# A change to a kernel

A Trainium2 kernel in Tile. Each change is traced through the code before it is run; then its result is given, and at the end why.

## The inputs

From the reference program:

~~~python
D_MODEL = 1024
BATCH = 1
SEQ = 512
DEPTH = 2
DEC_BATCH = 1
DEC_SEQ = 256
PAST_LEN = 128
GRID_W = 64
HEAD_DIM = 64
NA_HEADS = 8
NA_WIDTH = NA_HEADS * HEAD_DIM
NA_WIN_H_MAX = 8
NA_WIN_W = 16
GQA_Q_HEADS = 8
GQA_KV_HEADS = 2
GQA_Q_WIDTH = GQA_Q_HEADS * HEAD_DIM
GQA_KV_WIDTH = GQA_KV_HEADS * HEAD_DIM
ROPE_AXIS_DIM = HEAD_DIM // 2
ROPE_THETA = 10000.0
Q_BLOCK = 128
EPS = 1e-6
IN_SPLITS = (NA_WIDTH, NA_WIDTH, NA_WIDTH, NA_WIDTH,
             GQA_Q_WIDTH, GQA_KV_WIDTH, GQA_KV_WIDTH, GQA_Q_WIDTH,
             D_MODEL, D_MODEL)
D_IN = sum(IN_SPLITS)
kernel_name = "hybrid_natten_gqa_axial_encoder"
_drawn_inputs = setup_inputs
def setup_inputs(seed: int = 0) -> dict:
    key = jax.random.key(seed)
    ks = jax.random.split(key, 16)
    f32 = jnp.float32
    d = D_MODEL
    nrm = lambda k, shape: jax.random.normal(k, shape, dtype=f32)
    return {
        "x_prompt": nrm(ks[0], (BATCH, SEQ, d)),
        "x_sample": nrm(ks[1], (DEC_BATCH, DEC_SEQ, d)),
        "c_prompt": nrm(ks[2], (BATCH, d)),
        "c_sample": nrm(ks[3], (DEC_BATCH, d)),
        "norm_g": 1.0 + 0.02 * nrm(ks[4], (DEPTH, d)),
        "w_ada": nrm(ks[5], (DEPTH, d, 3 * d)) * (0.5 * d ** -0.5),
        "b_ada": 0.01 * nrm(ks[6], (DEPTH, 3 * d)),
        "w_in": nrm(ks[7], (DEPTH, d, D_IN)) * d ** -0.5,
        "b_gate": 0.01 * nrm(ks[8], (DEPTH, 2 * d)),
        "rpb": 0.02 * nrm(ks[9], (DEPTH, NA_HEADS, 2 * NA_WIN_H_MAX - 1, 2 * NA_WIN_W - 1)),
        "q_norm_g": 1.0 + 0.02 * nrm(ks[10], (DEPTH, HEAD_DIM)),
        "k_norm_g": 1.0 + 0.02 * nrm(ks[11], (DEPTH, HEAD_DIM)),
        "w_pa": nrm(ks[12], (DEPTH, NA_WIDTH, d)) * NA_WIDTH ** -0.5,
        "w_pb": nrm(ks[13], (DEPTH, GQA_Q_WIDTH, d)) * GQA_Q_WIDTH ** -0.5,
        "w_out": nrm(ks[14], (DEPTH, d, d)) * d ** -0.5,
        "final_g": 1.0 + 0.02 * nrm(ks[15], (d,)),
    }
def setup_inputs(seed=0):
    import zlib
    import numpy as np
    out = dict(_drawn_inputs(seed))
    spreads = {}
    factors = {'norm_g': 8.0,
     'b_ada': 8.0,
     'b_gate': 8.0,
     'rpb': 8.0,
     'q_norm_g': 8.0,
     'k_norm_g': 8.0,
     'final_g': 2.847}
    for name, (base, spread) in spreads.items():
        noise = np.random.default_rng([zlib.crc32(name.encode()), seed]).standard_normal(out[name].shape)
        drawn = base * np.exp(spread * noise) if base else spread * noise
        out[name] = __import__('jax').numpy.asarray(drawn.astype(out[name].dtype))
    for name, factor in factors.items():
        out[name] = (out[name] * factor).astype(out[name].dtype)
    return out
~~~

## The kernel

This version passes the check below. Parts that the changes do not touch are left out, as marked.

~~~python
from contextlib import ExitStack
import concourse.bass as bass
import concourse.tile as tile
from concourse import mybir
from concourse._compat import with_exitstack
F32 = mybir.dt.float32
F32R = mybir.dt.float32r
BF16 = mybir.dt.bfloat16
I32 = mybir.dt.int32
AF = mybir.ActivationFunctionType
ALU = mybir.AluOpType
AX = mybir.AxisListType
D = 1024
KC = 8
NP = 512
NS = 256
NT = NP + NS
DEPTH = 2
EPS = 1e-6
NGEN = 24
RPB_LEN = 1184
@with_exitstack
def trunk(ctx: ExitStack, tc: tile.TileContext, xT, wst, wad, vec, gain, trig, mask, eye, rpb, yT):
    nc = tc.nc
    A, V, G, T, S = nc.scalar, nc.vector, nc.gpsimd, nc.tensor, nc.sync
    const = ctx.enter_context(tc.tile_pool(name="const", bufs=1))
    hidp = ctx.enter_context(tc.tile_pool(name="hidp", bufs=1))
    wp = ctx.enter_context(tc.tile_pool(name="wp", bufs=2))
    vp = ctx.enter_context(tc.tile_pool(name="vp", bufs=2))
    genp = ctx.enter_context(tc.tile_pool(name="genp", bufs=1))
    ppool = ctx.enter_context(tc.tile_pool(name="ppool", bufs=4))
    ptp = ctx.enter_context(tc.tile_pool(name="ptp", bufs=2))
    up = ctx.enter_context(tc.tile_pool(name="up", bufs=1))
    bmp = ctx.enter_context(tc.tile_pool(name="bmp", bufs=2))
    smp = ctx.enter_context(tc.tile_pool(name="smp", bufs=6))
    drp = ctx.enter_context(tc.tile_pool(name="drp", bufs=1, space=bass.MemoryType.DRAM))
    ps_acc = ctx.enter_context(tc.tile_pool(name="ps_acc", bufs=3, space=bass.MemoryType.PSUM))
    ps_s = ctx.enter_context(tc.tile_pool(name="ps_s", bufs=2, space=bass.MemoryType.PSUM))
    ps_t = ctx.enter_context(tc.tile_pool(name="ps_t", bufs=2, space=bass.MemoryType.PSUM))
    ps_o = ctx.enter_context(tc.tile_pool(name="ps_o", bufs=1, space=bass.MemoryType.PSUM))
    ident = const.tile([128, 128], F32, name="ident")
    ones = const.tile([128, 128], F32, name="ones")
    masks = const.tile([128, 4, 256], BF16, name="masks")
    vecs = const.tile([128, 120], F32, name="vecs")
    cst = const.tile([128, 160], F32R, name="cst")
    csil = const.tile([128, 3, 16], F32, name="csil")
    ada_sc = const.tile([128, 8, 2], F32, name="ada_sc")
    ada_t = {}
    for l in range(DEPTH):
        for k in ("a", "shift", "gate"):
            ada_t[l, k] = const.tile([128, 8, 2], F32, name=f"ada_{k}{l}")
    bgh = const.tile([128, 32], F32, name="bgh")
    def v_c():
        return vecs[:, 0:16]
    def v_ng(l):
        return vecs[:, 16 + 8 * l:24 + 8 * l]
    def v_bada(l, s):
        o = 32 + 24 * l + 8 * s
        return vecs[:, o:o + 8]
    v_fg = vecs[:, 112:120]
    def pitch(ap):
        return ap.ap[0]
    def mm(out, lhsT, rhs, start, stop):
        T.matmul(out=out, lhsT=lhsT, rhs=rhs, start=start, stop=stop, skip_group_check=True)
    free = [f"g{i}" for i in range(NGEN)]
    owner = {}
    def galloc(shape, dtype, name):
        tag = free.pop(0)
        t = genp.tile(shape, dtype, tag=tag, name=name)
        owner[id(t)] = (tag, t)
        return t
    def gfree(t):
        tag, _ = owner.pop(id(t))
        free.append(tag)
# ... lines 75 to 81 left out
    srate = [0.5]
    def defer(k, fn):
        later.setdefault(step_no[0] + k, []).append(fn)
    def run_later():
        for fn in later.pop(step_no[0], []):
            fn()
    def slot_one():
        for fn in slots.pop(0):
            fn()
    def step(fn):
        fn()
        step_no[0] += 1
        run_later()
        if slots:
            credit[0] += rate[0]
            while credit[0] >= 1.0 and slots:
                credit[0] -= 1.0
                slot_one()
        else:
            credit[0] = 0.0
        if side:
            scredit[0] += srate[0]
            while scredit[0] >= 1.0 and side:
                scredit[0] -= 1.0
                side_one()
        else:
            scredit[0] = 0.0
    def side_one():
        for fn in side.pop(0):
            fn()
    def flush_later():
        while later:
            step_no[0] += 1
            run_later()
# ... lines 116 to 119 left out
    def w_load(upto):
        while loaded[0] < min(upto, n_half):
            i = loaded[0]
            r = wp.tile([128, 1024], F32, tag="raw", name="raw")
            S.dma_start(out=r, in_=wst[i])
            raws[i] = r
            loaded[0] += 1
# ... lines 127 to 129 left out
    def plan_chunk(name, nh):
        chunk_of[name] = (pos[0], nh)
        for k in range(nh):
            splits.append((name, k))
        pos[0] += nh
    done_split = [0]
    def split_one():
# ... lines 137 to 141 left out
        if k == 0:
            wts[name] = (
                wp.tile([128, 8, 256], F32R, tag="whi", name="whi"),
                wp.tile([128, 8, 256], F32R, tag="wlo", name="wlo"),
# ... lines 146 to 151 left out
        V.tensor_sub(out=lo[:, 4 * k:4 * k + 4, :], in0=rv, in1=h.bitcast(F32))
        done_split[0] += 1
        w_load(i + 3)
    def need_split(name):
        a, n = chunk_of[name]
        while done_split[0] < a + n:
            split_one()
    def ahead(name, at):
        a, n = chunk_of[name]
        nxt = a + n
        if done_split[0] <= nxt + 1 and done_split[0] >= nxt and nxt < len(splits):
            nm = splits[nxt][0]
            nn = chunk_of[nm][1]
            if done_split[0] < nxt + nn:
                split_one()
    hid = {}
    def make_hid(l, xs):
        rb = rms_bc(xs)
        pend = []
        for k in range(KC):
            x = xs[k]
            hi = hidp.tile([128, NT], F32R, tag=f"hh{k}", name=f"hh{k}")
            lo = hidp.tile([128, NT], F32R, tag=f"hl{k}", name=f"hl{k}")
# ... lines 175 to 186 left out
    def hid_lo(l, k, t1, hi, lo):
        for g, (o, n) in enumerate(((0, NP), (NP, NS))):
            V.scalar_tensor_tensor(
                out=lo[:, o:o + n], in0=t1[:, o:o + n], scalar=ada_t[l, "shift"][:, k, g:g + 1],
                in1=hi[:, o:o + n].bitcast(F32), op0=ALU.add, op1=ALU.subtract)
        gfree(t1)
    sq_state = {}
    def sumsq_add(k, x):
        if k == 0:
            a = galloc([128, NT], F32, "ssq")
            sq_state["a"] = a
            A.activation(out=a, in_=x, func=AF.Square)
        else:
            q = galloc([128, NT], F32, "sq")
            A.activation(out=q, in_=x, func=AF.Square)
            V.tensor_add(out=sq_state["a"], in0=sq_state["a"], in1=q)
            gfree(q)
    def newton(x, n):
        y = smp.tile([128, n], F32, tag=f"ny{n}", name="ny", bufs=1)
        a = smp.tile([128, n], F32, tag=f"na{n}", name="na", bufs=1)
        V.tensor_scalar(out=y.bitcast(I32), in0=x.bitcast(I32), scalar1=1, scalar2=None,
                        op0=ALU.logical_shift_right)
        V.tensor_scalar(out=y.bitcast(I32), in0=y.bitcast(I32), scalar1=-1, scalar2=0x5F3759DF,
                        op0=ALU.mult, op1=ALU.add)
        for _ in range(3):
            V.scalar_tensor_tensor(out=a, in0=y, scalar=-0.5, in1=y, op0=ALU.mult, op1=ALU.mult)
            V.tensor_mul(out=a, in0=a, in1=x)
            V.scalar_tensor_tensor(out=y, in0=a, scalar=1.5, in1=y, op0=ALU.add, op1=ALU.mult)
        return y
    fill = []
    def filler(n):
        for _ in range(n):
            if fill:
                for fn in fill.pop(0):
                    fn()
    def rms_bc(xs):
        acc = sq_state.pop("a")
        filler(3)
        ps = ps_t.tile([128, 6], F32, tag="t", name="ssps")
# ... lines 226 to 228 left out
        ms = smp.tile([128, 6], F32, tag="ms", name="ms")
        V.tensor_scalar(out=ms, in0=ps, scalar1=1.0 / D, scalar2=EPS, op0=ALU.mult, op1=ALU.add)
# ... lines 231 to 233 left out
        rb = [ps_s.tile([128, NP], F32, tag="s", name="rbp"), ps_s.tile([128, NS], F32, tag="s", name="rbs")]
        V.tensor_mul(out=dg, in0=ident.unsqueeze(1).to_broadcast([128, 6, 128]),
                     in1=r.unsqueeze(2).to_broadcast([128, 6, 128]))
# ... lines 237 to 246 left out
        dst = ada_t[l, key]
# ... lines 248 to 257 left out
        V.tensor_add(out=ada_sc, in0=src, in1=b)
# ... lines 259 to 263 left out
    def ada_rows(l, sec, i, acc, n):
        rows = smp.tile([4, 256], F32, tag="rows", name="rows", bufs=1)
        A.activation(out=rows[0:n, :], in_=acc[0:n, :], func=AF.Copy)
        return rows
    def ada_col(l, sec, i, rows, n):
        if i == 0:
            ada_cols[l, sec] = (const.tile([128, 8, 4], F32, tag="adacols", name="adacols", bufs=2), n)
        cols = ada_cols[l, sec][0]
        pt = ps_t.tile([128, 2, 4], F32, tag="t", name="adat")
        for m in range(2):
            T.transpose(pt[:, m, 0:n], rows[0:n, 128 * m:128 * m + 128], ident[0:n, 0:n])
        V.tensor_copy(out=cols[:, 2 * i:2 * i + 2, 0:n], in_=pt[:, :, 0:n])
        if i == 3:
            ada_fin(l, sec)
    def ada_slots(l, sec, split, alloc, free_, ahead_):
# ... lines 279 to 283 left out
        def load(k):
            raw[k] = alloc("raw", [128, 2, 256], F32)
            S.dma_start(out=raw[k], in_=wad[l, sec, k])
        def cut(k):
            h = alloc("hi", [128, 2, 256], F32R)
            lo = alloc("lo", [128, 2, 256], F32R)
            A.activation(out=h, in_=raw[k], func=AF.Copy)
            V.tensor_sub(out=lo, in0=raw[k], in1=h.bitcast(F32))
            free_(raw.pop(k))
            hl[k] = (h, lo)
        def mul(k):
            i, q = divmod(k, 4)
            if q == 0:
                cell[i] = ps_o.tile([128, 256], F32, tag="o", name="adap")
# ... lines 298 to 311 left out
        def rows_(i):
            cell[i, "r"] = ada_rows(l, sec, i, cell.pop(i), n)
        def col_(i):
            ada_col(l, sec, i, cell.pop((i, "r")), n)
# ... lines 316 to 324 left out
    def pool_alloc(kind, shape, dtype):
        if kind == "raw":
            return ppool.tile(shape, dtype, tag="p", name="adaraw")
        return ptp.tile(shape, dtype, tag="pth" if kind == "hi" else "ptl", name="adasplit")
    def gen_alloc(kind, shape, dtype):
        return galloc(shape, dtype, "ada" + kind)
    def token_chunk(name, evac, kouter=False):
        need_split(name)
        hi, lo = wts.pop(name)
        def mms(out, i, k, st):
            hh, hl = hid[k]
            sl = slice(128 * i, 128 * i + 128)
            mm(out, hh[:, sl], hi[:, k, :], st, False)
            mm(out, hh[:, sl], lo[:, k, :], False, False)
            mm(out, hl[:, sl], hi[:, k, :], False, k == KC - 1)
        if kouter:
            accs = [ps_acc.tile([128, 2, 256], F32, tag="acc", name="acct") for _ in range(3)]
            for k in range(KC):
                def f(k=k):
                    for i in range(6):
                        mms(accs[i // 2][:, i % 2, :], i, k, k == 0 and i % 2 == 0)
                    if k in (2, 4):
                        ahead(name, k)
                step(f)
            for b in range(3):
                evac(b, accs[b])
            return
        cur = {}
        for b in range(3):
            for j in range(4):
                def f(b=b, j=j):
                    if j == 0:
                        cur[b] = ps_acc.tile([128, 2, 256], F32, tag="acc", name="acct")
                    i = 2 * b + j // 2
                    for k in range(4 * (j % 2), 4 * (j % 2) + 4):
                        mms(cur[b][:, j // 2, :], i, k, k == 0 and j == 0)
                    if j == 3:
                        evac(b, cur[b])
                    if b == 0 and j == 2 or b == 1 and j == 1:
                        ahead(name, j)
                step(f)
    def feat_chunk(name, src, nk, evac, ksteps=2):
        need_split(name)
        hi, lo = wts.pop(name)
        cur = {}
        per = ksteps
        def mms(out, m, g, k, st):
            xh, xl = src[k]
            sl = slice(0, NP) if g == 0 else slice(NP, NT)
            ms = slice(128 * m, 128 * m + 128)
            mm(out, hi[:, k, ms], xh[:, sl], st, False)
            mm(out, hi[:, k, ms], xl[:, sl], False, False)
            mm(out, lo[:, k, ms], xh[:, sl], False, k == nk - 1)
        cnt = [0]
        for g in range(2):
            for m in range(2):
                kk = per * (1 + g)
                for k0 in range(0, nk, kk):
                    def f(g=g, m=m, k0=k0, kk=kk):
                        if k0 == 0:
                            if g == 0:
                                cur[m, 0] = ps_acc.tile([128, NP], F32, tag="acc", name="accp")
                            elif m == 0:
                                s_ = ps_acc.tile([128, 2, NS], F32, tag="acc", name="accs")
                                cur[0, 1] = s_[:, 0, :]
                                cur[1, 1] = s_[:, 1, :]
                        for k in range(k0, k0 + kk):
                            mms(cur[m, g], m, g, k, k == 0 and (g == 0 or m == 0))
                        if k0 + kk == nk:
                            if g == 0:
                                evac(m, 0, cur[m, 0])
                            elif m == 1:
                                evac(0, 1, cur[0, 1])
                                evac(1, 1, cur[1, 1])
                        cnt[0] += 1
                        if cnt[0] in (3, 6):
                            ahead(name, k0)
                    step(f)
    RNG = ((0, NP), (NP, NS))
    def evac_v(v4, b, acc):
        tiles = slice(2 * b, 2 * b + 2)
        vv = v4[:, tiles].rearrange("p t (r e) (u d) -> p (t r) (e u) d", e=2, u=2)
        base = v4[:, tiles]
        off = base.offset
        pp = pitch(base)
        hi_o = bass.AP(base.tensor, off, [pp, [256, 4], [192, 2], [1, 64]])
        lo_o = bass.AP(base.tensor, off + 64, [pp, [256, 4], [64, 2], [1, 64]])
        src = acc.rearrange("p t (r e d) -> p (t r) e d", e=2, d=64)
        A.activation(out=hi_o, in_=src, func=AF.Copy)
        V.tensor_sub(out=lo_o, in0=src, in1=hi_o.bitcast(F32))
    def evac_q(Q, hp, src, sl, fold=False, scale=0.125):
        p0 = 64 * hp
        p1 = 64 - p0
# ... lines 418 to 423 left out
        for s, a, b in pieces:
# ... lines 425 to 429 left out
            V.scalar_tensor_tensor(out=lo, in0=s, scalar=scale, in1=h.bitcast(F32), op0=ALU.mult, op1=ALU.subtract)
    def evac_k(Kh, Kl, hp, src, sl):
        p0 = 64 * hp
        p1 = 64 - p0
        h = Kh[p0:p0 + 64, sl]
        A.activation(out=h, in_=src[p0:p0 + 64], func=AF.Copy)
        A.activation(out=Kh[p1:p1 + 64, sl], in_=src[p0:p0 + 64], func=AF.Copy)
        V.tensor_sub(out=Kl[p0:p0 + 64, sl], in0=src[p0:p0 + 64], in1=h.bitcast(F32))
        V.tensor_sub(out=Kl[p1:p1 + 64, sl], in0=src[p0:p0 + 64], in1=h.bitcast(F32))
    def evac_o(dst, hp, op, o, n):
        p0 = 64 * hp
        p1 = 64 - p0
        tmp = smp.tile([128, NP], F32, tag="otmp", name="otmp", bufs=1)
        A.activation(out=tmp[p0:p0 + 64, 0:n], in_=op[p1:p1 + 64, 0:n], func=AF.Copy, scale=0.5)
        V.scalar_tensor_tensor(out=dst[p0:p0 + 64, o:o + n], in0=op[p0:p0 + 64, 0:n], scalar=0.5,
                               in1=tmp[p0:p0 + 64, 0:n], op0=ALU.mult, op1=ALU.add)
    def evac_pt(t):
        h = ptp.tile([128, 2, 256], F32R, tag="pth", name="pth")
        lo = ptp.tile([128, 2, 256], F32R, tag="ptl", name="ptl")
        A.activation(out=h, in_=t, func=AF.Copy)
        V.tensor_sub(out=lo, in0=t, in1=h.bitcast(F32))
        return h, lo
    def bm_build(l, h):
        U = up.tile([128, 1184], F32, tag="u", name="u")
# ... lines 454 to 456 left out
        bm = bmp.tile([128, 4, 256], F32, tag="bm", name="bm")
        pp = pitch(U)
        def pv(kc0, nk):
            return bass.AP(U.tensor, U.offset + 472 - 15 * kc0, [pp, [-15, nk], [-1, 8]])
        def sv(kk0, nk):
            return bass.AP(U.tensor, U.offset + 474 + 708 - 15 * kk0, [pp, [-15, nk], [-1, 4]])
        def add(o, mk, u, r):
            G.tensor_tensor(out=o.rearrange("p (c r) -> p c r", r=r), in0=u,
                            in1=mk.rearrange("p (c r) -> p c r", r=r), op=ALU.add)
# ... lines 466 to 473 left out
    def na_slots(l, h, base, Q, Kh, Kl, v4, dst, on_done, first):
        st = {}
        hp = h % 2
        hi4 = h % 4
        def at(k, fn):
            while len(slots_abs) <= base + k:
                slots_abs.append([])
            slots_abs[base + k].append(fn)
        def qk(i):
            if i >= 4:
                c = NP + 128 * (i - 4)
                return Q[:, c:c + 128], [K[:, NP:NT] for K in (Kh, Kl)]
            if i == 0:
                ks = [bass.AP(K.tensor, K.offset, [pitch(K), [384, 2], [1, 128]]) for K in (Kh, Kl)]
                return Q[:, 0:128], ks
            return Q[:, 128 * i:128 * i + 128], [K[:, 128 * (i - 1):128 * (i - 1) + 256] for K in (Kh, Kl)]
        def scores(u):
            sp = ps_s.tile([128, 2, 256], F32, tag="s", name="sp")
            for j in range(2):
                q, ks = qk(2 * u + j)
                mm(sp[:, j, :], q, ks[0], j == 0, False)
                mm(sp[:, j, :], q, ks[1], False, True)
            P = ppool.tile([128, 2, 256], F32, tag="p", name="p")
            ss = smp.tile([128, 8], F32, tag="ss", name="ss")
            bm = st["bm"]
            for j in range(2):
                bi = (1, 0, 0, 0, 2, 3)[2 * u + j]
                V.tensor_tensor_reduce(out=P[:, j, :], in0=sp[:, j, :], in1=bm[:, bi, :], scale=-1.0,
                                       scalar=3e38, op0=ALU.add, op1=ALU.min, accum_out=ss[:, j:j + 1])
            st["p", u] = (P, ss)
        def exps(u):
            P, ss = st["p", u]
            for j in range(2):
                A.activation(out=P[:, j, :], in_=P[:, j, :], func=AF.Exp, scale=-1.0,
                             bias=ss[:, j:j + 1], accum_out=ss[:, 2 + j:3 + j])
        def norm(u):
            P, ss = st["p", u]
            V.reciprocal(out=ss[:, 4:6], in_=ss[:, 2:4])
            for j in range(2):
                V.tensor_scalar(out=P[:, j, :], in0=P[:, j, :], scalar1=ss[:, 4 + j:5 + j], scalar2=None,
                                op0=ALU.mult)
        def p_of(i, b):
            return st["p", i // 2][0][:, i % 2, 128 * b:128 * b + 128]
        def trans(w):
            t = ps_t.tile([128, 2, 256], F32, tag="t", name="tp")
            if w == 2:
                for b in range(2):
                    for j in range(2):
                        T.transpose(t[:, b, 128 * j:128 * j + 128], p_of(4 + j, b), ident)
            else:
                for q in range(2):
                    blk = 2 * w + q
                    if blk in (0, 3):
                        src = p_of(0, 0 if blk == 0 else 1)
                        o = t[:, q, :]
                        T.transpose(bass.AP(o.tensor, o.offset, [pitch(o), [192, 2], [1, 64]]), src, ident)
                        T.transpose(t[:, q, 64:192], p_of(1 if blk == 0 else 3, 0 if blk == 0 else 1), ident)
                    else:
                        T.transpose(t[:, q, 0:128], p_of(blk, 1), ident)
                        T.transpose(t[:, q, 128:256], p_of(blk + 1, 0), ident)
            st["t", w] = t
        def ev(w):
            st["pt", w] = evac_pt(st.pop(("t", w)))
        def pv_p():
            o = ps_o.tile([128, NP], F32, tag="o", name="op")
            n = 0
            for blk in (0, 3, 1, 2):
                c = (0, 64, 192, 256)[blk]
                for pt in st["pt", blk // 2]:
                    mm(o[:, c:c + 256], v4[:, blk, hi4, :], pt[:, blk % 2, :], n == 0, n == 7)
                    n += 1
            st["o"] = o
        def pv_s():
            o = ps_o.tile([128, NP], F32, tag="o", name="os")
            n = 0
            for b in range(2):
                for pt in st["pt", 2]:
                    mm(o[:, 0:256], v4[:, 4 + b, hi4, :], pt[:, b, :], n == 0, n == 3)
                    n += 1
            st["o"] = o
        def pre():
            if first:
                st["bm"] = bm_build(l, h)
            else:
                st["bm"] = bms.pop((l, h))
            if h < 7:
                bms[l, h + 1] = bm_build(l, h + 1)
        at(0, pre)
        for u in range(3):
            at(u, lambda u=u: scores(u))
            at(u + 1, lambda u=u: exps(u))
            at(u + 2, lambda u=u: norm(u))
        at(4, lambda: trans(0))
        at(5, lambda: ev(0))
        at(5, lambda: trans(1))
        at(6, lambda: ev(1))
        at(7, pv_p)
        at(8, lambda: evac_o(dst, hp, st.pop("o"), 0, NP))
        at(8, lambda: trans(2))
        at(9, lambda: ev(2))
        at(10, pv_s)
        at(11, lambda: evac_o(dst, hp, st.pop("o"), NP, NS))
        at(3, on_done)
    def gqa_slots(base, h, Q, Kh, Kl, vg, dst, on_done):
        st = {}
        hp = h % 2
        vi = 2 * (h // 4) + hp
        def at(k, fn):
            while len(slots_abs) <= base + k:
                slots_abs.append([])
            slots_abs[base + k].append(fn)
        def scores(i):
            sp = ps_s.tile([128, 512], F32, tag="s", name="gsp")
            ss = smp.tile([128, 8], F32, tag="ss", name="gss")
            if i < 4:
                q = Q[:, 128 * i:128 * i + 128]
                mm(sp, q, Kh[:, 0:NP], True, False)
                mm(sp, q, Kl[:, 0:NP], False, True)
                V.tensor_reduce(out=ss[:, 0:1], in_=sp, axis=AX.X, op=ALU.max, negate=True)
            else:
                for j in range(2):
                    c = NP + 128 * j
                    mm(sp[:, 256 * j:256 * j + 256], Q[:, c:c + 128], Kh[:, NP:NT], j == 0, False)
                    mm(sp[:, 256 * j:256 * j + 256], Q[:, c:c + 128], Kl[:, NP:NT], False, True)
                V.tensor_reduce(out=ss[:, 0:2], in_=sp.rearrange("p (a b) -> p a b", a=2), axis=AX.X,
                                op=ALU.max, negate=True)
            st["s", i] = (sp, ss)
        def exps(i):
            sp, ss = st["s", i]
            P = ppool.tile([128, 512], F32, tag="p", name="gp")
            if i < 4:
                A.activation(out=P, in_=sp, func=AF.Exp, bias=ss[:, 0:1], accum_out=ss[:, 2:3])
            else:
                for j in range(2):
                    A.activation(out=P[:, 256 * j:256 * j + 256], in_=sp[:, 256 * j:256 * j + 256], func=AF.Exp,
                                 bias=ss[:, j:j + 1], accum_out=ss[:, 2 + j:3 + j])
            st["p", i] = P
        def norm(i):
            _, ss = st.pop(("s", i))
            P = st["p", i]
            n = 1 if i < 4 else 2
            w = 512 // n
            V.reciprocal(out=ss[:, 4:4 + n], in_=ss[:, 2:2 + n])
            for j in range(n):
                V.tensor_scalar(out=P[:, w * j:w * j + w], in0=P[:, w * j:w * j + w],
                                scalar1=ss[:, 4 + j:5 + j], scalar2=None, op0=ALU.mult)
        def trans(half, w):
            t = ps_t.tile([128, 2, 256], F32, tag="t", name="gtp")
            for q in range(2):
                for j in range(2):
                    if half < 2:
                        b = 2 * w + q
                        src = st["p", 2 * half + j][:, 128 * b:128 * b + 128]
                    else:
                        src = st["p", 4][:, 256 * j + 128 * q:256 * j + 128 * q + 128]
                    T.transpose(t[:, q, 128 * j:128 * j + 128], src, ident)
            st["t", half, w] = t
        def ev(half, w):
            st["pt", half, w] = evac_pt(st.pop(("t", half, w)))
        def pv(half):
            o = ps_o.tile([128, NP], F32, tag="o", name="go")
            nb = 4 if half < 2 else 2
            n = 0
            for b in range(nb):
                for pt in st["pt", half, b // 2]:
                    mm(o[:, 0:256], vg[:, (b if half < 2 else 4 + b), vi, :], pt[:, b % 2, :], n == 0, n == 2 * nb - 1)
                    n += 1
            st["o", half] = o
        def ov(half):
            evac_o(dst, hp, st.pop(("o", half)), 256 * half, 256)
        for i, k in enumerate((0, 1, 2, 3, 8)):
            at(k, lambda i=i: scores(i))
            at(k + 1, lambda i=i: exps(i))
            at(k + 2, lambda i=i: norm(i))
        at(4, lambda: trans(0, 0))
        at(5, lambda: ev(0, 0))
        at(5, lambda: trans(0, 1))
        at(6, lambda: ev(0, 1))
        at(7, lambda: pv(0))
        at(8, lambda: ov(0))
        at(8, lambda: trans(1, 0))
        at(9, lambda: ev(1, 0))
        at(9, lambda: trans(1, 1))
        at(10, lambda: ev(1, 1))
        at(11, lambda: pv(1))
        at(12, lambda: ov(1))
        at(12, lambda: trans(2, 0))
        at(13, lambda: ev(2, 0))
        at(14, lambda: pv(2))
        at(15, lambda: ov(2))
        at(9, on_done)
    bms = {}
    slots_abs = []
    def push_slots(upto=None):
        n = len(slots_abs) if upto is None else min(upto, len(slots_abs))
        while pushed[0] < n:
            slots.append(slots_abs[pushed[0]])
            pushed[0] += 1
# ... lines 672 to 688 left out
    def nxt(name):
        assert todo.pop(0) == name, name
    with tc.manual_schedule():
# ... lines 692 to 695 left out
        xs_tiles = [vp.tile([128, 4, NT], F32, tag="v", name="x0") for _ in range(2)]
# ... lines 697 to 700 left out
        V.scalar_tensor_tensor(out=u, in0=th, scalar=1.0, in1=v_c(), op0=ALU.add, op1=ALU.mult)
        V.tensor_scalar(out=cs, in0=u, scalar1=0.5, scalar2=None, op0=ALU.mult)
        c4 = cst[:, 0:32].rearrange("p (k f) -> p k f", f=4)
        csv = cs.rearrange("p (k g) -> p k g", g=2)
        V.tensor_copy(out=c4[:, :, 0:2], in_=csv)
        V.tensor_sub(out=c4[:, :, 2:4], in0=csv, in1=c4[:, :, 0:2].bitcast(F32))
        V.tensor_scalar(out=bgh, in0=vecs[:, 80:112], scalar1=0.5, scalar2=None, op0=ALU.mult)
# ... lines 708 to 726 left out
        for l in range(DEPTH):
# ... lines 728 to 733 left out
            def va(i, kouter):
                nxt(("va", l, i))
                cell = {}
                def evv(b, acc):
                    if not cell:
                        cell[0] = vp.tile([128, 6, 4, 128], F32R, tag="v", name="v4")
                    evac_v(cell[0], b, acc)
                token_chunk(("va", l, i), evv, kouter)
                v4s[i] = cell[0]
# ... lines 743 to 748 left out
            for p in range(4):
# ... lines 750 to 752 left out
                Kls = [galloc([128, NT], F32R, "Kl") for _ in range(2)]
                def evp(m, g, ps, Qs=Qs, Khs=Khs, Kls=Kls):
                    o, n = RNG[g]
                    for hp in range(2):
                        if m == 0:
                            evac_q(Qs[hp], hp, ps, slice(o, o + n), fold=g == 0)
                        else:
                            evac_k(Khs[hp], Kls[hp], hp, ps, slice(o, o + n))
                feat_chunk(("pair", l, p), hid, KC, evp)
                oa[p] = galloc([128, NT], F32, "oa")
                for hp in range(2):
                    h = 2 * p + hp
                    def dn(hp=hp, Qs=Qs, Khs=Khs, Kls=Kls):
                        gfree(Qs[hp])
                        gfree(Khs[hp])
                        gfree(Kls[hp])
                    na_slots(l, h, slot_base, Qs[hp], Khs[hp], Kls[hp], v4s[h // 4], oa[p], dn, h == 0)
                    slot_base += 8
                push_slots(slot_base)
            gn = galloc([128, 4, 64], F32, "gn")
            S.dma_start(out=gn, in_=gain[l].unsqueeze(0).to_broadcast([128, 4, 64]))
            tr = galloc([128, 6, 2, 64], F32, "tr")
# ... lines 775 to 784 left out
            GQ = [None] * 8
            GK = []
            def rope_evac(nh, tab, cell, b, acc):
                w = 64 * nh
                src = acc[:, :, 0:w].rearrange("p t (h d) -> p t h d", d=64)
                if not cell:
                    cell["r"] = [galloc([128, 3, 256], F32, "rr") for _ in range(2 if nh == 4 else 1)]
                    cell["ss"] = smp.tile([128, 6, nh], F32, tag=f"qss{nh}", name="qss", bufs=2)
# ... lines 793 to 826 left out
            def qb(i):
                nxt(("qb", l, i))
                cell = {}
                token_chunk(("qb", l, i), lambda b, acc: rope_evac(4, tabs[0], cell, b, acc))
                def fin():
                    cell["o"] = rope_finish(4, cell)
                def tr_(pr):
                    Qs = [galloc([128, NT], F32R, "GQ") for _ in range(2)]
                    o = cell["o"]
                    for g, (c, n) in enumerate(RNG):
                        t = ps_t.tile([128, n], F32, tag="t", name="qt")
                        for j in range(n // 128):
                            T.transpose(t[:, 128 * j:128 * j + 128], o[4 * g + j][:, 128 * pr:128 * pr + 128], ident)
                        for hp in range(2):
                            evac_q(Qs[hp], hp, t, slice(c, c + n))
                    for hp in range(2):
                        GQ[4 * i + 2 * pr + hp] = Qs[hp]
                    if pr == 1:
                        for t_ in cell["r"]:
                            gfree(t_)
                defer(2, fin)
                defer(4, lambda: tr_(0))
                defer(6, lambda: tr_(1))
            qb(0)
            qb(1)
            nxt(("kvb", l))
            cell = {}
            vg = vp.tile([128, 6, 4, 128], F32R, tag="v", name="vg")
            GK = []
            def kv_evac(b, acc):
                rope_evac(2, tabs[1], cell, b, acc)
                base = vg[:, 2 * b:2 * b + 2]
                pp = pitch(base)
                src = acc[:, :, 128:256].rearrange("p t (k d) -> p t k d", d=64)
                for e in range(2):
                    hi = bass.AP(base.tensor, base.offset + 192 * e, [pp, [512, 2], [256, 2], [1, 64]])
                    lo = bass.AP(base.tensor, base.offset + 64 + 64 * e, [pp, [512, 2], [256, 2], [1, 64]])
                    A.activation(out=hi, in_=src, func=AF.Copy)
                    V.tensor_sub(out=lo, in0=src, in1=hi.bitcast(F32))
            token_chunk(("kvb", l), kv_evac)
            def kfin():
                cell["o"] = rope_finish(2, cell)
            def ktr():
                o = cell["o"]
                GK.extend([[galloc([128, NT], F32R, "GK") for _ in range(2)] for _ in range(2)])
                for g, (c, n) in enumerate(RNG):
                    t = ps_t.tile([128, n], F32, tag="t", name="kt")
                    for j in range(n // 128):
                        T.transpose(t[:, 128 * j:128 * j + 128], o[4 * g + j], ident)
                    for hp in range(2):
                        evac_k(GK[hp][0], GK[hp][1], hp, t, slice(c, c + n))
                for t_ in cell["r"]:
                    gfree(t_)
                for t_ in tabs:
                    gfree(t_)
            defer(1, kfin)
            defer(2, ktr)
            push_slots()
            oaz = {}
            def zev(m, o, zt, chunk, ps, g):
                c, n = RNG[g]
                sl = slice(c, c + n)
                k = 2 * chunk + m
                src = o[k]
                if g == 0:
                    zt[m] = galloc([128, NT], F32, "zt")
                z = zt[m]
                A.activation(out=z[:, sl], in_=ps, func=AF.Tanh, scale=0.5)
                V.scalar_tensor_tensor(out=z[:, sl], in0=z[:, sl], scalar=1.0, in1=ps, op0=ALU.add, op1=ALU.mult)
                if g == 1:
                    def fin():
                        hi = galloc([128, NT], F32R, "zh")
                        lo = galloc([128, NT], F32R, "zl")
                        G.tensor_mul(out=z, in0=z, in1=src)
                        gfree(src)
                        o.pop(k)
                        A.activation(out=hi, in_=z, func=AF.Copy)
                        V.tensor_sub(out=lo, in0=z, in1=hi.bitcast(F32))
                        gfree(z)
                        oaz[k] = (hi, lo)
                    defer(1 + 2 * m, fin)
            def zchunk(kind, o, need):
                for i in range(2):
                    nxt((kind, l, i))
                    zt = {}
                    feat_chunk((kind, l, i), hid, KC, lambda m, g, ps: zev(m, o, zt, i, ps, g))
                flush_later()
            while slots and len(slots_abs) - pushed[0] + len(slots) > 0 and slots:
                slot_one()
            zchunk("za", oa, None)
# ... lines 917 to 922 left out
                    def alloc_ob(pr=pr):
                        ob[pr] = galloc([128, NT], F32, "ob")
# ... lines 925 to 927 left out
                def gdn(h=h):
                    gfree(GQ[h])
                    if h % 4 == 3:
                        gfree(GK[h // 4][0])
                        gfree(GK[h // 4][1])
                class Lazy:
                    def __init__(self, pr):
                        self.pr = pr
                    def __getitem__(self, ix):
                        return ob[self.pr][ix]
# ... lines 938 to 942 left out
            for br, (gk, pk) in enumerate((("ga", "pa"), ("gb", "pb"))):
                if br == 1:
# ... lines 945 to 949 left out
                    if l + 1 < DEPTH:
                        for s_ in (1, 0):
                            side.extend(ada_slots(l + 1, s_, True, pool_alloc, lambda t: None, 3))
                        srate[0] = len(side) / 100.0
                for i in range(4):
                    nxt((gk, l, i))
                    ths = {}
                    def gev(m, g, ps):
                        c, n = RNG[g]
                        bc = 16 * l + 8 * br + 2 * i + m
                        if g == 0:
                            ths[m] = galloc([128, NT], F32, "th")
                        A.activation(out=ths[m][:, c:c + n], in_=ps, func=AF.Tanh, scale=0.5,
                                     bias=bgh[:, bc:bc + 1])
                    feat_chunk((gk, l, i), hid, KC, gev)
                    nxt((pk, l, i))
                    def yev(m, g, ps):
                        c, n = RNG[g]
                        k = 2 * i + m
                        t = ths[m]
                        V.scalar_tensor_tensor(out=t[:, c:c + n], in0=t[:, c:c + n], scalar=1.0, in1=ps,
                                               op0=ALU.add, op1=ALU.mult)
                        if g == 1:
                            if br == 0:
                                mrg[k] = t
                            else:
                                def fin():
                                    a = mrg.pop(k)
                                    G.tensor_add(out=t, in0=t, in1=a)
                                    gfree(a)
                                    if k >= 6:
                                        hi = hidp.tile([128, NT], F32R, tag=f"hh{k}", name="mh")
                                        lo = hidp.tile([128, NT], F32R, tag=f"hl{k}", name="ml")
                                    else:
                                        hi = galloc([128, NT], F32R, "mh")
                                        lo = galloc([128, NT], F32R, "ml")
                                    A.activation(out=hi, in_=t, func=AF.Copy)
                                    V.tensor_sub(out=lo, in0=t, in1=hi.bitcast(F32))
                                    gfree(t)
                                    merged[k] = (hi, lo)
                                defer(1 + m, fin)
                    feat_chunk((pk, l, i), oaz, 4, yev)
                if br == 1:
                    flush_later()
                for hi, lo in oaz.values():
                    gfree(hi)
                    gfree(lo)
            xn_tiles = [vp.tile([128, 4, NT], F32, tag="v", name="xn") for _ in range(2)]
            xn = [xn_tiles[k // 4][:, k % 4, :] for k in range(KC)]
            xdn = drp.tile([D, NT], F32, name=f"xd{l}")
            xsrc = xT if l == 0 else xd
            res = {}
            def ld(k):
                if k < KC:
                    res[k] = galloc([128, NT], F32, "res")
                    S.dma_start(out=res[k], in_=xsrc[128 * k:128 * k + 128, :])
            ld(0)
            ld(1)
            for i in range(4):
                nxt(("wo", l, i))
                def wev(m, g, ps):
                    c, n = RNG[g]
                    k = 2 * i + m
                    V.scalar_tensor_tensor(out=xn[k][:, c:c + n], in0=ps, scalar=ada_t[l, "gate"][:, k, g:g + 1],
                                           in1=res[k][:, c:c + n], op0=ALU.mult, op1=ALU.add)
                    if g == 1:
                        gfree(res.pop(k))
                        sumsq_add(k, xn[k])
                        if l + 1 < DEPTH:
                            S.dma_start(out=xdn[128 * k:128 * k + 128, :], in_=xn[k])
                        ld(k + 2)
                feat_chunk(("wo", l, i), merged, KC, wev)
            for k, (hi, lo) in merged.items():
                if k < 6:
                    gfree(hi)
                    gfree(lo)
# ... lines 1026 to 1041 left out
def _layout(inputs):
# ... lines 1043 to 1046 left out
    def to_T(x, rows):
        cols = x.shape[0] // rows
        return x.reshape(rows, cols, D).transpose(1, 0, 2).reshape(rows * cols, D).T
# ... lines 1050 to 1054 left out
    def halves(w):
        k = w.shape[0] // 512
        return [w[512 * i:512 * i + 512].reshape(4, 128, 256).transpose(1, 0, 2).reshape(128, 1024) for i in range(k)]
    def hperm(w):
        n = w.shape[1] // 64
        return w.reshape(w.shape[0], n, 64)[:, :, perm].reshape(w.shape[0], n * 64)
    def cols(w, sl, i, n=256):
        return w[:, sl][:, n * i:n * i + n]
    st = []
# ... lines 1064 to 1086 left out
    def col(v):
        return v.reshape(-1, 128).T
# ... lines 1089 to 1105 left out
    NEG = -1e30
# ... lines 1107 to 1127 left out
_INS = ["xT", "wst", "wad", "vec", "gain", "trig", "mask", "eye", "rpb"]
def kernel(**inputs):
# ... lines 1130 to 1134 left out
    args = [
        nc.dram_tensor(f"in_{n}", arrays[n].shape, mybir.dt.from_np(arrays[n].dtype), kind="ExternalInput").ap()
        for n in _INS
    ]
    args.append(nc.dram_tensor("out_y", (D, NT), F32, kind="ExternalOutput").ap())
# ... lines 1140 to 1143 left out
    def back(t, rows):
        cols = t.shape[1] // rows
        return np.ascontiguousarray(t.T.reshape(cols, rows, D).transpose(1, 0, 2).reshape(1, rows * cols, D))
    return back(y[:, :NP], 8), back(y[:, NP:], 4)
~~~

## The check

Each version is built for the chip and then run in the instruction-level simulator with its race detector on. The run must end, and the outputs must be finite and agree with the reference within bounds. A version can fail by a data race, a semaphore race, a deadlock, NaN or inf, wrong values, a read of memory that it has not written, or a refusal by the build. The simulator fills memory that was never written with NaN and refuses most reads of bytes that still belong to an earlier tile. Tile gives a tile its slot at its first write; tiles of one tag take their slots in the order in which the code first writes them, while other ready work may be reordered; a deadlock over slots is found when the kernel is built.

## Change 1, to the kernel above

~~~diff
--- before.py
+++ after.py
@@ -343,11 +343,11 @@
                 def f(k=k):
                     for i in range(6):
                         mms(accs[i // 2][:, i % 2, :], i, k, k == 0 and i % 2 == 0)
+                        if k == KC - 1 and i % 2 == 1:
+                            evac(i // 2, accs[i // 2])
                     if k in (2, 4):
                         ahead(name, k)
                 step(f)
-            for b in range(3):
-                evac(b, accs[b])
             return
         cur = {}
         for b in range(3):
@@ -359,7 +359,7 @@
                     for k in range(4 * (j % 2), 4 * (j % 2) + 4):
                         mms(cur[b][:, j // 2, :], i, k, k == 0 and j == 0)
                     if j == 3:
-                        evac(b, cur[b])
+                        defer(2, lambda: evac(b, cur[b]))
                     if b == 0 and j == 2 or b == 1 and j == 1:
                         ahead(name, j)
                 step(f)
@@ -392,10 +392,10 @@
                             mms(cur[m, g], m, g, k, k == 0 and (g == 0 or m == 0))
                         if k0 + kk == nk:
                             if g == 0:
-                                evac(m, 0, cur[m, 0])
+                                defer(2, lambda: evac(m, 0, cur[m, 0]))
                             elif m == 1:
-                                evac(0, 1, cur[0, 1])
-                                evac(1, 1, cur[1, 1])
+                                defer(2, lambda: evac(0, 1, cur[0, 1]))
+                                defer(2, lambda: evac(1, 1, cur[1, 1]))
                         cnt[0] += 1
                         if cnt[0] in (3, 6):
                             ahead(name, k0)
@@ -493,6 +493,9 @@
                 q, ks = qk(2 * u + j)
                 mm(sp[:, j, :], q, ks[0], j == 0, False)
                 mm(sp[:, j, :], q, ks[1], False, True)
+            st["s", u] = sp
+        def bias_max(u):
+            sp = st.pop(("s", u))
             P = ppool.tile([128, 2, 256], F32, tag="p", name="p")
             ss = smp.tile([128, 8], F32, tag="ss", name="ss")
             bm = st["bm"]
@@ -561,19 +564,20 @@
         at(0, pre)
         for u in range(3):
             at(u, lambda u=u: scores(u))
-            at(u + 1, lambda u=u: exps(u))
-            at(u + 2, lambda u=u: norm(u))
-        at(4, lambda: trans(0))
-        at(5, lambda: ev(0))
-        at(5, lambda: trans(1))
-        at(6, lambda: ev(1))
-        at(7, pv_p)
-        at(8, lambda: evac_o(dst, hp, st.pop("o"), 0, NP))
-        at(8, lambda: trans(2))
-        at(9, lambda: ev(2))
-        at(10, pv_s)
-        at(11, lambda: evac_o(dst, hp, st.pop("o"), NP, NS))
+            at(u + 1, lambda u=u: bias_max(u))
+            at(u + 2, lambda u=u: exps(u))
+            at(u + 3, lambda u=u: norm(u))
         at(3, on_done)
+        at(6, lambda: trans(0))
+        at(7, lambda: ev(0))
+        at(7, lambda: trans(1))
+        at(8, lambda: ev(1))
+        at(9, pv_p)
+        at(9, lambda: trans(2))
+        at(10, lambda: evac_o(dst, hp, st.pop("o"), 0, NP))
+        at(10, lambda: ev(2))
+        at(12, pv_s)
+        at(13, lambda: evac_o(dst, hp, st.pop("o"), NP, NS))
     def gqa_slots(base, h, Q, Kh, Kl, vg, dst, on_done):
         st = {}
         hp = h % 2
@@ -584,17 +588,22 @@
             slots_abs[base + k].append(fn)
         def scores(i):
             sp = ps_s.tile([128, 512], F32, tag="s", name="gsp")
-            ss = smp.tile([128, 8], F32, tag="ss", name="gss")
             if i < 4:
                 q = Q[:, 128 * i:128 * i + 128]
                 mm(sp, q, Kh[:, 0:NP], True, False)
                 mm(sp, q, Kl[:, 0:NP], False, True)
-                V.tensor_reduce(out=ss[:, 0:1], in_=sp, axis=AX.X, op=ALU.max, negate=True)
             else:
                 for j in range(2):
                     c = NP + 128 * j
                     mm(sp[:, 256 * j:256 * j + 256], Q[:, c:c + 128], Kh[:, NP:NT], j == 0, False)
                     mm(sp[:, 256 * j:256 * j + 256], Q[:, c:c + 128], Kl[:, NP:NT], False, True)
+            st["s", i] = sp
+        def rowmax(i):
+            sp = st["s", i]
+            ss = smp.tile([128, 8], F32, tag="ss", name="gss")
+            if i < 4:
+                V.tensor_reduce(out=ss[:, 0:1], in_=sp, axis=AX.X, op=ALU.max, negate=True)
+            else:
                 V.tensor_reduce(out=ss[:, 0:2], in_=sp.rearrange("p (a b) -> p a b", a=2), axis=AX.X,
                                 op=ALU.max, negate=True)
             st["s", i] = (sp, ss)
@@ -643,25 +652,26 @@
             evac_o(dst, hp, st.pop(("o", half)), 256 * half, 256)
         for i, k in enumerate((0, 1, 2, 3, 8)):
             at(k, lambda i=i: scores(i))
-            at(k + 1, lambda i=i: exps(i))
-            at(k + 2, lambda i=i: norm(i))
-        at(4, lambda: trans(0, 0))
-        at(5, lambda: ev(0, 0))
-        at(5, lambda: trans(0, 1))
-        at(6, lambda: ev(0, 1))
-        at(7, lambda: pv(0))
-        at(8, lambda: ov(0))
-        at(8, lambda: trans(1, 0))
-        at(9, lambda: ev(1, 0))
-        at(9, lambda: trans(1, 1))
-        at(10, lambda: ev(1, 1))
-        at(11, lambda: pv(1))
-        at(12, lambda: ov(1))
-        at(12, lambda: trans(2, 0))
-        at(13, lambda: ev(2, 0))
-        at(14, lambda: pv(2))
-        at(15, lambda: ov(2))
-        at(9, on_done)
+            at(k + 1, lambda i=i: rowmax(i))
+            at(k + 2, lambda i=i: exps(i))
+            at(k + 3, lambda i=i: norm(i))
+        at(10, on_done)
+        at(6, lambda: trans(0, 0))
+        at(7, lambda: ev(0, 0))
+        at(7, lambda: trans(0, 1))
+        at(8, lambda: ev(0, 1))
+        at(9, lambda: pv(0))
+        at(10, lambda: ov(0))
+        at(9, lambda: trans(1, 0))
+        at(10, lambda: ev(1, 0))
+        at(10, lambda: trans(1, 1))
+        at(11, lambda: ev(1, 1))
+        at(13, lambda: pv(1))
+        at(14, lambda: ov(1))
+        at(13, lambda: trans(2, 0))
+        at(14, lambda: ev(2, 0))
+        at(16, lambda: pv(2))
+        at(17, lambda: ov(2))
     bms = {}
     slots_abs = []
     def push_slots(upto=None):
@@ -768,7 +778,8 @@
                         gfree(Kls[hp])
                     na_slots(l, h, slot_base, Qs[hp], Khs[hp], Kls[hp], v4s[h // 4], oa[p], dn, h == 0)
                     slot_base += 8
-                push_slots(slot_base)
+                defer(3, lambda n=slot_base: push_slots(n))
+            flush_later()
             gn = galloc([128, 4, 64], F32, "gn")
             S.dma_start(out=gn, in_=gain[l].unsqueeze(0).to_broadcast([128, 4, 64]))
             tr = galloc([128, 6, 2, 64], F32, "tr")
@@ -844,9 +855,9 @@
                     if pr == 1:
                         for t_ in cell["r"]:
                             gfree(t_)
-                defer(2, fin)
-                defer(4, lambda: tr_(0))
-                defer(6, lambda: tr_(1))
+                defer(3, fin)
+                defer(5, lambda: tr_(0))
+                defer(7, lambda: tr_(1))
             qb(0)
             qb(1)
             nxt(("kvb", l))
@@ -879,9 +890,8 @@
                     gfree(t_)
                 for t_ in tabs:
                     gfree(t_)
-            defer(1, kfin)
-            defer(2, ktr)
-            push_slots()
+            defer(3, kfin)
+            defer(4, ktr)
             oaz = {}
             def zev(m, o, zt, chunk, ps, g):
                 c, n = RNG[g]
@@ -909,8 +919,7 @@
                 for i in range(2):
                     nxt((kind, l, i))
                     zt = {}
-                    feat_chunk((kind, l, i), hid, KC, lambda m, g, ps: zev(m, o, zt, i, ps, g))
-                flush_later()
+                    feat_chunk((kind, l, i), hid, KC, lambda m, g, ps, zt=zt, i=i: zev(m, o, zt, i, ps, g))
             while slots and len(slots_abs) - pushed[0] + len(slots) > 0 and slots:
                 slot_one()
             zchunk("za", oa, None)
@@ -954,7 +963,7 @@
                 for i in range(4):
                     nxt((gk, l, i))
                     ths = {}
-                    def gev(m, g, ps):
+                    def gev(m, g, ps, i=i, ths=ths):
                         c, n = RNG[g]
                         bc = 16 * l + 8 * br + 2 * i + m
                         if g == 0:
@@ -963,7 +972,7 @@
                                      bias=bgh[:, bc:bc + 1])
                     feat_chunk((gk, l, i), hid, KC, gev)
                     nxt((pk, l, i))
-                    def yev(m, g, ps):
+                    def yev(m, g, ps, i=i, ths=ths):
                         c, n = RNG[g]
                         k = 2 * i + m
                         t = ths[m]
@@ -989,8 +998,7 @@
                                     merged[k] = (hi, lo)
                                 defer(1 + m, fin)
                     feat_chunk((pk, l, i), oaz, 4, yev)
-                if br == 1:
-                    flush_later()
+                flush_later()
                 for hi, lo in oaz.values():
                     gfree(hi)
                     gfree(lo)
@@ -1007,7 +1015,7 @@
             ld(1)
             for i in range(4):
                 nxt(("wo", l, i))
-                def wev(m, g, ps):
+                def wev(m, g, ps, i=i):
                     c, n = RNG[g]
                     k = 2 * i + m
                     V.scalar_tensor_tensor(out=xn[k][:, c:c + n], in0=ps, scalar=ada_t[l, "gate"][:, k, g:g + 1],
@@ -1019,6 +1027,7 @@
                             S.dma_start(out=xdn[128 * k:128 * k + 128, :], in_=xn[k])
                         ld(k + 2)
                 feat_chunk(("wo", l, i), merged, KC, wev)
+            flush_later()
             for k, (hi, lo) in merged.items():
                 if k < 6:
                     gfree(hi)
~~~

### Trace

1. The hunks, in order.
 - `token_chunk`, kouter: each `evac` moves inside the step at k=7, after odd i (tag "acc", 3 banks).
 - `token_chunk` and `feat_chunk`: evacs are deferred by 2 steps.
 - NA: `bias_max` is split from `scores`. `exps`, `norm` and the later stages move to higher slots (tags "s", "p", "ss", "t", "pth"/"ptl", "o").
 - GQA: `rowmax` is split from `scores`. `exps` moves to k+2, `norm` to k+3, and the tail ends at slot 17.
 - The pair loop defers `push_slots(n)` by 3 and adds a flush.
 - The qb and kvb finishes move later, and the bare `push_slots()` after kvb goes away.
 - - `zchunk` loses its flush, closures bind `i` and `ths`, the flush after br 1 now follows each br, and one is added after wo.

2. Do the deferred lambdas bind late? In `defer(2, lambda: evac(b, cur[b]))`, b is a parameter of `f`. In feat_chunk, m is as well. `br` inside `gev` and `yev` is still late, but the unconditional `flush_later()` at the end of each branch runs them before br changes. `wev` is flushed before l changes. `zt=zt, i=i` closes the z case.

3. PSUM acc. A pair chunk has 4+4+2+2=12 steps. The m=0,g=0 tile is written in steps 1-4 and evacuated at 6. m=1 takes steps 5-8 and leaves at 10. The shared g=1 tile takes 9-12 and leaves at 14. At step 9 the live tiles are m=1 and the shared one; at 13 the shared one and the next chunk's first. The pk chunk has 2+2+1+1 steps: tiles start at 1, 3, 5 and leave at 4, 6, 8, and the next chunk starts at 7. At most three are live, so three banks suffice. In the kouter case, evac 0 follows i=1 at k=7, after its last matmul.

4. Is a value used before its deferred writer? `v4s[i] = cell[0]` runs after step 12, and the b=0 evac ran at step 6, so the cell exists. The pair push runs at +3 and the last pair evac at +2, so Q and K are written before scores. `fin` at +3 follows rope_evac at +2. `kfin` at +3 and `ktr` at +4 keep their order. gev g=1 runs at pk step 2 and yev m=0 at pk step 4. The last za fins land at ga steps 3 and 5, before the pa chunk reads `oaz`. All of these hold.

5. NA ring counts at period 8 (`slot_base += 8`).
 - Tag "s": scores at 0,1,2, last read by bias_max at 1,2,3, so two banks are enough.
 - Tag "p": written at 1,2,3. P0 and P1 are last read at 7 (trans(1)), P2 at 9. The next head writes at 9,10,11, which four slots cover.
 - Tag "pth": ev 7, 8; pv_p 9; ev 10; pv_s 12; the next head's ev is at 15.
 - Tag "o": 9/10, 12/13, then 17. `on_done` at 3 follows scores(2) at slot 2.
 NA is clean.

6. The NA tail. Head 7 has base 56, and its last fn is at 56+13=69. The pair pushes stop at 64, so slots 64..69 (ev(1), pv_p, trans(2), evac_o P, ev(2), pv_s, evac_o S) need another push. The removed `push_slots()` came before `while slots ...: slot_one()`, which drains only pushed slots. `zchunk("za", oa, None)` then reads oa[3] in `G.tensor_mul(out=z, in0=z, in1=src)` and calls `gfree(src)`. Could another push cover it? Lines 775 to 784 are left out and might hold one, so this stays a suspicion. If none exists, oa[3]'s upper half is unwritten at that read. A later evac_o, if one is still emitted, would also access a tile whose tag has been handed on, which makes the tag's next owner wait on a later instruction.

7. GQA ring counts. The call with its base is left out. The stage numbers fit period 8: the old ov(2) at 15 meets the next pv(0) at 7+8=15, and the new ov(2) at 17 meets 9+8=17. At period 8:
 - Tag "p": exps at 2,3,4,5,10. P3' at 13 takes P4's slot, last read by trans(2,0) at 13, which was appended earlier by the older head. This holds.
 - Tag "pth": ev(0,1)' at 16 takes ev(2,0)'s slot, read by pv(2) at 16, again appended first. This holds.
 - Tag "o": ov(2) at 17 precedes pv(0)' at 17. This holds.
 - Tag "ss": six slots cover lifetimes of two slots each.

8. GQA tag "s", two banks. Within one head, scores(2) at slot 2 reuses sp0, and exps(0) at slot 2 was appended earlier by the i=0 pass. scores(3) likewise follows exps(1). Across heads:
 - slot 8: `scores(4)` of head h writes sp4, then head h+1's scores(0) writes sp0'. Both banks are held.
 - slot 9: rowmax(4), rowmax(0)', then scores(1)' makes its first write and needs sp4's bank.
 - slot 10: `at(k + 2, lambda i=i: exps(i))` with k=8 is sp4's last reader.
 Does anything free the bank at 9? rowmax(4) reads sp4, but exps(4) reads it again: `A.activation(out=P[:, 256 * j:...], in_=sp[:, 256 * j:...]`. Before the change exps(4) stood at slot 9, appended before scores(1)', so the ring closed. Now the allocation precedes the release in program order.

9. Can it still drain? ScalarE and TensorE have separate queues, so exps(4) could in principle run while the PE waits, if later work may pass the blocked allocation. Under `tc.manual_schedule()` the code order is the schedule on each engine. A first write whose slot is released only by a later instruction on the same engine then has no slot, and that is found at build. How strictly manual order binds the allocator is not printed. The period is inferred as well; at 9 or more, scores(1)' would fall in slot 10 behind exps(4).

10. Remaining places. genp: during the za overlap GQ 8, GK 4, oaz 4, oa 2, zt 2, ob 1 is 21, and a fin peaks at 23 of 24. In ga the count depends on the unseen rate. vg's first write at kvb step 6 needs heads 0-3 finished by slot 37, which also depends on the rate. No new operand form appears, because the split reductions keep their operands.

11. Weighing. The step 8 cycle over the two "s" banks needs the apparent head period of 8 and also an allocator order that keeps exps(4) from running while the PE waits, which is not printed; it would be met at build. The step 6 tail, if real, may hand on a tag that a later instruction still accesses, which also tends towards a slot cycle before any unwritten read can be simulated. The forecast is a deadlock over slots. What keeps a pass open is a head period or allocator order that the printed lines do not show.

Verdict before the run: it deadlocks (chance of passing: 30 in 100).

### Result

The version read memory that it had not written, or went out of bounds.

~~~text
RuntimeError: Attempt to read data for sbuf tensor oa_1964 (id: 278) accessed memory that's potentially conflicting with
  - Q_876 (line 69, id: 145)
~~~

## Trying a fix

Step 6 found this. The read tile, oa_1964, is likely oa[3], whose upper partitions head 7 had not written when zev's fin read them; Q_876 is the tag's earlier owner. The removed push_slots() must again precede the drain loop.

~~~diff
--- before.py
+++ after.py
@@ -893,4 +893,5 @@
             defer(3, kfin)
             defer(4, ktr)
+            push_slots()
             oaz = {}
             def zev(m, o, zt, chunk, ps, g):
~~~

With push_slots() back after the kvb chunk, slots 64 to 69 are in the queue before the drain loop, so both evac_o calls of head 7 precede the za reads and gfree(src). The later slot numbers stay. The new risk is the left-out GQA base: if it assumes the old tail of 68 slots, stages at 68 and 69 would be lost. The failing version got past the build, which speaks against the cycle of step 8. Chance of passing: 77 in 100.

The patched version passed the check.

The run confirms that the restored `push_slots()` clears the refused read and uncovers no second fault; the patched version was not run on a chip. It cures the fault: head 7's tail is emitted before the multiply. It takes back one removed line and keeps the new stages and deferrals. In the printed code, a push anywhere between the pair loop and the drain would also put the tail ahead of the multiply. The forecast's worry about the GQA base concerned left-out lines, and no loss appeared.

## Why change 1 failed

The rule comes from the code: `slot_one` pops from `slots`, so in the printed code a stage in `slots_abs` is emitted only after `push_slots` has moved it there. Before the change, the bare push moved head 7's last slots, then 64 to 67, ahead of the drain. A chip would be harmed too: by the code's order the multiply would take stale `Q` bytes as attention output and give wrong values (not run).

The trace in hindsight. Step 6 reached the missing tail and then left it as a suspicion. Step 11 claimed that it "tends towards a slot cycle before any unwritten read can be simulated", and nothing supports that. The program built, and `oa[3]` already had its slot from head 6's first write, so the half-written read was the failure to rank first.

Step 8's cycle at "slot 9" rests on a head period of 8, which step 7 inferred because "The stage numbers fit period 8". No printed line gives the GQA bases. The patched version keeps the same GQA stages and builds, so no such deadlock arises.

Step 3 is one step late. `defer` uses `step_no[0]` before `step` increments it, so evacs queued in steps 4, 8 and 12 run at the end of steps 5, 9 and 13, and the pk ones at 3, 5 and 7. Its conclusion of three banks survives. The same slip runs through steps 4 and 10: the b=0 evac and vg's first write fall at the end of step 5, not 6, gev g=1 at pk step 1, yev m=0 at pk step 3, and the last za fins at ga steps 2 and 4. The orders that step 4 draws from them still hold.

To carry over. When a change lengthens a stage table or removes a bare `push_slots()`, compare the last head's base plus last stage with the pushed bound, and check that a push covers it and that it is emitted before the first full read of the result.
